# A change to a kernel

A Trainium2 kernel in raw Bass. Each change is traced through the code before it is run; then its result is given, and at the end why.

## The inputs

From the reference program:

~~~python
D_MODEL = 2048
BATCH = 1
SEQ = 256
DEPTH = 1
CHUNK = 64
CONV_WIDTH = D_MODEL
CONV_K = 3
SSM_WIDTH = D_MODEL // 2
SSM_GROUP = 16
SSM_GROUPS = SSM_WIDTH // SSM_GROUP
SSM_STATE = 64
DT_MIN = 0.001
DT_MAX = 0.1
RMS_EPS = 1e-6
_SIZES = (CONV_WIDTH, CONV_WIDTH, CONV_WIDTH, CONV_WIDTH,
          SSM_WIDTH, SSM_WIDTH,
          D_MODEL, D_MODEL)
N_IN = int(sum(_SIZES))
SPLITS = tuple(int(s) for s in np.cumsum(_SIZES)[:-1])
HEAD_DIM = 64
ATTN_WIDTH = D_MODEL // 2
RWKV_WIDTH = D_MODEL - ATTN_WIDTH
N_ATTN_HEADS = ATTN_WIDTH // HEAD_DIM
N_RWKV_HEADS = RWKV_WIDTH // HEAD_DIM
DILATED_PATTERNS = ((128, 1), (512, 4), (2048, 16))
REL_BUCKETS = 32
REL_MAX_DIST = 2048
RWKV_DECAY_RANK = max(32, int(round(1.8 * RWKV_WIDTH ** 0.5 / 32)) * 32)
RWKV_A_RANK = max(32, int(round(1.8 * RWKV_WIDTH ** 0.5 / 32)) * 32)
RWKV_GATE_RANK = max(32, int(round(0.6 * RWKV_WIDTH ** 0.8 / 32)) * 32)
IN_COLS = 3 * ATTN_WIDTH + RWKV_COLS
GN_EPS = 64e-5
def setup_inputs(seed=0):
    out = dict(first_inputs(seed))
    for name, value in second_inputs(seed + 1).items():
        if name != "x":
            out[name + "_2"] = value
    return out
def setup_inputs(seed=0):
    import zlib
    import numpy as np
    out = dict(_drawn_inputs(seed))
    spreads = {}
    factors = {'norm_g': 4.303,
     'a_re': 64.0,
     'a_im': 64.0,
     'log_dt': 64.0,
     'b_re': 64.0,
     'b_im': 64.0,
     'c_re': 64.0,
     'c_im': 64.0,
     'b_glu': 64.0,
     'rwkv_w_up_2': 2.884,
     'rwkv_a0_2': 3.196,
     'rwkv_k_k_2': 28.604,
     'rwkv_ln_w_2': 2.88,
     'rwkv_ln_b_2': 7.432}
    for name, (base, spread) in spreads.items():
        noise = np.random.default_rng([zlib.crc32(name.encode()), seed]).standard_normal(out[name].shape)
        drawn = base * np.exp(spread * noise) if base else spread * noise
        out[name] = __import__('jax').numpy.asarray(drawn.astype(out[name].dtype))
    for name, factor in factors.items():
        out[name] = (out[name] * factor).astype(out[name].dtype)
    return out
~~~

## The kernel

This version passes the check below. Parts that the changes do not touch are left out, as marked.

~~~python
import math
from contextlib import ExitStack
import numpy as np
import concourse.bass as bass
from concourse import mybir
F32 = mybir.dt.float32
F32R = mybir.dt.float32r
BF16 = mybir.dt.bfloat16
ALU = mybir.AluOpType
ACT = mybir.ActivationFunctionType
AX = mybir.AxisListType
P = 128
L = 256
D = 2048
KB = D // P
# ... lines 16 to 24 left out
CH = 64
NCH = L // CH
# ... lines 27 to 49 left out
PCOLS = {}
# ... lines 51 to 58 left out
CCOLS = {}
# ... lines 60 to 77 left out
class Links:
# ... lines 79 to 90 left out
    def done(self, turns):
        assert self.k == self.per, f"the loop's body has {self.k} links"
        self.base, self.k, self.i = self.turned + self.per * turns, 0, None
def hybrid_kernel(nc, wmain, wdown, bst_dram, cst_dram, par_dram, const_dram, x_dram, lora_dram,
                  gup_dram, bias_dram, out_dram):
    ctx = ExitStack()
    with ctx:
        base = -(-nc.sbuf_base // 64) * 64
        ctx.enter_context(nc.sbuf_tensor("arena", [P, nc.sbuf_usable_end // 4 - base // 4 - 32], F32))
        K = 1024
        def at(name, offset, shape, dtype=F32):
            return nc.alloc_sbuf_tensor_at(name, [P, *shape], dtype, offset=base + offset)
        def sem(name):
            return ctx.enter_context(nc.semaphore(name))
# ... lines 105 to 119 left out
        gg = at("gg", small + 14 * K, [KB])
# ... lines 121 to 156 left out
        sv = {n: wk("s_" + n, 48 + i / 8, [STATE_TILES]) for i, n in enumerate(
            ["dt", "theta", "kk", "t0", "t1", "t2", "abs", "sin", "cos", "er", "den", "lr", "li",
# ... lines 159 to 175 left out
        kr, rr, vr = zr[:, 0:8, :], zr[:, 8:16, :], zr[:, 16:24, :]
        pc = at("chunk_decay", small + 8 * K + 256, [8, NCH])
        gup = wk("g_up", 72, [2, 1024])
        bkc = wk("bk_chunk", 32, [8, 2, CH])
        ga, *grs = (wk(n, o, [2, 8, CH]) for n, o in (("g_a", 88), ("g_r_even", 36), ("g_r_odd", 92)))
        st = wk("stack", 48, [8, 2, CH])
        bkt = wk("bk_tokens", 52, [8, P])
        mat = {n: wk("m_" + n, o, [8, CH]) for n, o in [
            ("n", 96), ("f", 98), ("nt", 40), ("w", 42), ("n2", 44), ("n2t", 46), ("n4", 56),
            ("n4t", 58), ("md", 60)]}
        xv = at("x_chunk", small + 6 * K, [8, CH])
        state = wk("state", 62, [8, CH])
        gsb = [at("out_gate_a", small + 2 * K, [4, L]), wk("out_gate_b", 72, [4, L])]
        gsq, grt = wk("gn_square", 76, [8, CH]), wk("gn_root", 78, [8, CH])
        vt = wk("v_tok", 100, [2, P])
# ... lines 191 to 198 left out
        main = ctx.enter_context(nc.psum_tensor("ps_main", [P, 4, 512], F32))
        aux = ctx.enter_context(nc.psum_tensor("ps_aux", [P, 4, 512], F32))
# ... lines 201 to 205 left out
        def cst(name):
            c, w = CCOLS[name]
            return const[:, c:c + w]
        zero_b, mask_b = cst("zero").bitcast(BF16), cst("inchunk").bitcast(BF16)
# ... lines 210 to 241 left out
        staged, core_mm, core_act, core_dve = sem("staged"), sem("core_mm"), sem("core_act"), sem("core_dve")
        x_half = sem("x_half")
        core_pre, core_start = sem("core_pre"), sem("core_start")
        gn_mm, gn_mean, gn_sq, gn_var, gn_log, gn_root, gn_done = (
            sem(n) for n in ("gn_mm", "gn_mean", "gn_sq", "gn_var", "gn_log", "gn_root", "gn_done"))
# ... lines 247 to 255 left out
        wa_free, x3h_ready = [sem("wa_free0"), sem("wa_free1")], sem("x3h_ready")
        def down_width(u):
            return U if u < 5 else U // 2
        def hrow(h):
            return slice(64 * h, 64 * h + 64)
        GO = 1
        SCAN_BU, SCAN_IN, SCAN_Y = 0, (0, 1, 4, 5), 9
        KINDS = ("za", "v", "cg", "bg", "ga") * 2
        def conv_bank(p):
            return p - p // 5
        def bu_at(t):
            return aux[:, (0, 1, 3, 2)[t], :].rearrange("p (a n) -> p a n", a=2)
# ... lines 268 to 281 stand in the diff
        def heads(banks):
# ... lines 283 to 289 stand in the diff
            while last and k - n >= 0 and order[k - n] in left_out:
                n += 1
            return n
        block = ctx.enter_context(nc.Block())
        @block.sync
        def _(sp):
            for c in (0, 2):
                sp.dma_start(x0[:, 4 * c:4 * c + 4, :], x_dram[:, 4 * c:4 * c + 4, :]).then_inc(x_loaded[c], 16)
# ... lines 298 to 317 left out
            for c, (j0, j1) in enumerate(OUT_PIECES):
# ... lines 319 to 322 left out
        def _(pool):
# ... lines 324 to 332 left out
            def scan_out(i, t):
# ... lines 334 to 343 left out
                nc.gpsimd.tensor_tensor(h[:, t % 2, 1, :], o1[:, 1, :], o2[:, 0, :], ALU.add).then_inc(h_ready, 1)
            def scan_block(i, last=False):
                scan_out(i, 0)
                scan_out(i, 1)
                if not last:
# ... lines 349 to 351 left out
                if not last:
# ... lines 353 to 376 left out
            link.done(SB - 1)
# ... lines 378 to 385 left out
            def add_count(i, s):
                pool.wait_ge(bias_loaded[s], i * 16 + 16)
                nc.gpsimd.tensor_tensor(biasb[:, s, :, :], biasb[:, s, :, :],
                                        cst("lncount").unsqueeze(1).to_broadcast([P, 2, 384]), ALU.add)\
# ... lines 390 to 404 left out
        def _(act):
            def split_hi(n, width=U):
# ... lines 407 to 410 left out
                nc.scalar.activation(whi[:, s, 0:width], raw[:, s, 0:width], ACT.Copy).then_inc(hi_ready, 1)
# ... lines 412 to 438 left out
            def normal_hi(k):
                j0, j1 = PIECES[k]
                act.wait_ge(xn_ready, k + 1)
                nc.scalar.activation(xh[:, j0:j1, :], x0[:, j0:j1, :], ACT.Copy).then_inc(xhi_ready, 1)
# ... lines 443 to 451 left out
            for b in range(8):
# ... lines 453 to 457 left out
                if b == 3:
                    act.wait_ge(ssq_ready, 1)
                    nc.scalar.activation(tmp[:, 0, :], aux[:, 3, 0:L], ACT.Sqrt, bias=eps0, scale=1.0 / D).then_inc(root_ready, 1)
# ... lines 461 to 466 left out
                drain(ACT.Copy, uraw[:, b, :], bank(At(g0 + b)), At(g0 + b))
            c, w = PCOLS["log_dt"]
            def scan_parameters(b):
# ... lines 470 to 474 left out
                if b == 2:
# ... lines 476 to 480 left out
                    nc.scalar.activation(sv["cos"][:, :], sv["abs"][:, :], ACT.Sin, scale=-SIN_SCALE,
                                         bias=cst("halfpi")).then_inc(s_act, 1)
# ... lines 483 to 491 left out
            def angles(i):
                c, _ = CCOLS["iota"]
# ... lines 494 to 497 left out
            def trig(i):
# ... lines 499 to 502 left out
                nc.scalar.activation(cosi[:, :, :], cosi[:, :, :], ACT.Sin, scale=-SIN_SCALE,
                                     bias=cst("halfpi")).then_inc(trig_ready, 1)
            n0, g0 = UNIT0["conv"], BLOCK0["conv"]
            def conv(i, i0, last=False):
                for p, kind in enumerate(KINDS):
# ... lines 508 to 523 left out
                    elif kind == "v":
                        finished(n + 1)
                        act.wait_ge(bank_free[(g.c - 3) % 4], At(g.c - 3, 8, i).turns(4, 1))
                        drain(ACT.Copy, vbuf, bank(g), g)
# ... lines 528 to 557 left out
            for b in range(16):
                split_hi(At(n0 + 2 * b + 3))
                split_hi(At(n0 + 2 * b + 4))
                if b in (2, 4, 6, 8):
# ... lines 562 to 564 left out
                    nc.scalar.activation(ybh[:, j:j + 2, :], ug[:, j:j + 2, :], ACT.Copy).then_inc(ybh_ready, 1)
# ... lines 566 to 574 left out
            for b in range(16):
                split_hi(At(n0 + b + 3))
                act.wait_ge(f_ready, b + 1)
                nc.scalar.activation(mh[:, b, :], f[:, b % 2, :], ACT.Copy).then_inc(mh_ready, 1)
# ... lines 579 to 588 left out
            def root(src, dst, scale, eps="eps"):
                nc.scalar.activation(dst, src, ACT.Sqrt, bias=cst(eps), scale=scale).then_inc(norm_root, 1)
            n0 = UNIT0["lora"]
            for b in range(3):
                split_hi(At(n0 + 2 * b + 3))
                split_hi(At(n0 + 2 * b + 4))
                if b == 0:
                    act.wait_ge(ms_ready, 1)
                    nc.scalar.activation(tmp[:, 0, :], tmp[:, 1, :], ACT.Sqrt).then_inc(norm_root, 1)
                    root(aux[:, 3, 0:L], sq[:, 1, :], 1.0 / D)
# ... lines 599 to 606 left out
            for b in range(24):
                split_hi(At(n0 + 2 * b + 3))
                split_hi(At(n0 + 2 * b + 4))
                if b < 8:
                    act.wait_ge(up_mm, b + 1)
                    nc.scalar.activation(sw[:, b, :], aux[:, b % 2, 0:L], ACT.Sigmoid, bias=par_c("w0", b))
                    nc.scalar.activation(aa[:, b, :], aux[:, 2 + b % 2, 0:L], ACT.Sigmoid, bias=par_c("a0", b))\
                        .then_inc(up_act, 1)
                if 1 <= b <= 8:
                    j = b - 1
                    act.wait_ge(rkv_out, j + 1)
                    nc.scalar.activation(bb[:, j, :], kr[:, j, :], ACT.Copy, scale=par_c("k_k", j))
                    nc.scalar.activation(rs[:, j, :], kr[:, j, :], ACT.Square, scale=par_c("k_k", j)).then_inc(kk_ready, 1)
                if b in (9, 10):
                    act.wait_ge(up_act, 8)
                    act.wait_ge(affine_par, 1)
                    for j in range(4 * b - 36, 4 * b - 32):
                        ins = nc.scalar.activation(ba[:, j, :], aa[:, j, :], ACT.Identity, bias=gg[:, j:j + 1],
# ... lines 625 to 632 left out
                if b == 13:
                    act.wait_ge(kk_clamped, 1)
                    nc.scalar.activation(rs[:, :, :], rs[:, :, :], ACT.Ln).then_inc(act_log, 1)
# ... lines 636 to 639 left out
                if b in (17, 18):
                    act.wait_ge(kk_unit, 1)
                    act.wait_ge(rkv_out, 16)
                    for j in range(4 * b - 68, 4 * b - 64):
                        ins = nc.scalar.activation(rs[:, j, :], rr[:, j, :], ACT.Copy, scale=par_c("r_k", j))
                    ins.then_inc(rk_ready, 1)
            def aux_all(lo_, hi_):
                return aux[:, lo_:hi_, :].rearrange("p b n -> p (b n)").rearrange("p (j n) -> p j n", n=L)
            def exps(p):
                for h in range(2):
                    act.wait_ge(max_ready, 2 * p + h + 1)
                    for q, w in enumerate((slice(0, P), slice(P, 384))):
# ... lines 652 to 654 left out
            def values(p):
# ... lines 656 to 658 left out
                nc.scalar.activation(vt[:, :, :].rearrange("p b n -> p (b n)"), aux[:, 2 + p % 2, L:2 * L], ACT.Copy)\
                    .then_inc(vt_sb, 1)
            def probs(p):
# ... lines 662 to 664 left out
                for h in range(2):
                    ins = nc.scalar.activation(pt[:, h, :], aux[:, h, 0:384], ACT.Copy)
# ... lines 667 to 682 left out
            def wout_hi():
                split_hi(At(n0 + first[0] + 3))
                first[0] += 1
            def out_gate(c):
                act.wait_ge(gu_mm, 4 * (c // 2) + 4)
                half = gsb[c // 2]
                nc.scalar.activation(half[:, 2 * (c % 2):2 * (c % 2) + 2, :].rearrange("p j n -> p (j n)"),
                                     main[:, c % 2, :], ACT.Copy).then_inc(gate_sb, 1)
            def gate_weight():
                act.wait_ge(gate_mixed, 1)
                for j in range(8):
                    g = gsb[j // 4][:, j % 4, :]
                    nc.scalar.activation(g, g, ACT.Copy, scale=par_c("ln_w", j))
            def toks(i):
                return slice(i * CH, (i + 1) * CH)
            def square(i):
                act.wait_ge(gn_mean, i + 1)
# ... lines 700 to 706 stand in the diff
                act.wait_ge(gn_log, i + 1)
                nc.scalar.activation(grt[:, :, :], grt[:, :, :], ACT.Exp, scale=-0.5).then_inc(gn_root, 1)
            def rwkv_high(i, t):
                act.wait_ge(gn_done, i + 1)
                nc.scalar.activation(rwh[:, :, t], vr[:, :, t], ACT.Copy).then_inc(rwh_ready, 1)
            out_gate(0)
            out_gate(1)
# ... lines 714 to 716 left out
            def core(i, last):
                def copy(name, dst):
                    act.wait_ge(core_mm, i * len(MM) + MM[name] + GO)
                    nc.scalar.activation(dst[:, :, :].rearrange("p j n -> p (j n)"), heads(OUT[name]), ACT.Copy)\
                        .then_inc(core_act, 1)
                def exchanged(name, dst):
                    act.wait_ge(core_mm, i * len(MM) + MM[name] + GO)
                    for h in range(2):
# ... lines 725 to 731 stand in the diff
                    ins = nc.scalar.activation(st[hrow(1 - h), :, h, :], heads(OUT["vt"])[hrow(1 - h), :]
                                               .rearrange("p (j n) -> p j n", n=CH), ACT.Copy)
                ins.then_inc(core_act, 1)
# ... lines 735 to 742 stand in the diff
                ins.then_inc(core_act, 1)
# ... lines 744 to 751 stand in the diff
                else:
                    gate_weight()
                copy("mt", mat["n2"])
                act.wait_ge(core_mm, i * len(MM) + MM["sa"] + GO)
                nc.scalar.activation(st[hrow(1), :, 1, :], heads(OUT["sa"])[hrow(1), :].rearrange("p (j n) -> p j n", n=CH),
                                     ACT.Copy).then_inc(core_act, 1)
                if last:
                    act.wait_ge(staged, NCH)
                    rwkv_high(1, slice(0, 2 * CH))
                    rwkv_high(2, toks(2))
# ... lines 762 to 779 stand in the diff
                g = At(BLOCK0["woutb"] + j)
                act.wait_ge(bank_free[g.c % 4], g.turns(4, 1))
                nc.scalar.activation(x3h[:, j, :], x[:, j, :], ACT.Copy, scale=par_c("norm2", j)).then_inc(x3h_ready, 1)
                nc.scalar.activation(sq[:, j % 2, :], x[:, j, :], ACT.Square).then_inc(sq_ready, 1)
            for b in range(KB):
                split_hi(At(n0 + b + 3))
                if b:
# ... lines 787 to 789 left out
            def ffn(i):
                for b in range(4):
                    split_hi(At(n0 + 2 * b + 3, 8, i))
                    split_hi(At(n0 + 2 * b + 4, 8, i))
                    if b == 0 and i is None:
                        act.wait_ge(norm_sum, 2)
                        root(aux[:, 3, 0:L], tmp[:, 0, :], 1.0 / D)
# ... lines 797 to 802 left out
            def down(i, c=0, last=False):
                for b in range(4):
                    for u in range(6):
                        if not (last and 6 * b + u + 3 >= 24):
# ... lines 807 to 811 left out
                    ins = nc.scalar.activation(xj, xj, ACT.Copy, scale=par_c("final2", j))
                    if last and b == 3:
# ... lines 814 to 818 left out
            root(aux[:, 3, 0:L], tmp[:, 0, :], 1.0 / D)
        @block.vector
        def _(dve):
# ... lines 822 to 831 left out
            def bank(g):
                return main[:, g.c % 4, 0:L]
# ... lines 834 to 873 left out
            def squares_sum(c):
                dve.wait_ge(xsq_ready, c + 1)
                V.tensor_tensor(xsq[0][:, :, :], xsq[0][:, :, :], xsq[2 - c % 2][:, :, :], ALU.add).then_inc(xsq_taken, 1)
# ... lines 877 to 891 left out
            for b in range(8):
# ... lines 893 to 895 left out
                if b == 1:
                    squares_sum(2)
                    squares_sum(3)
                    V.tensor_tensor(xsq[0][:, 0:2, :], xsq[0][:, 0:2, :], xsq[0][:, 2:4, :], ALU.add).then_inc(xsq_summed, 1)
# ... lines 900 to 924 left out
                    link(V.scalar_tensor_tensor(s["t1"], s["kk"], -PI_B, s["t0"], ALU.mult, ALU.add))
# ... lines 926 to 932 left out
                    link(V.tensor_tensor(s["t1"], rho[:, :], s["sin"], ALU.mult))
# ... lines 934 to 955 left out
            def scan_in(i, t):
# ... lines 957 to 971 left out
                V.tensor_tensor_scan(g[:, 1, :], r, g[:, 1, :], 0.0, ALU.mult, ALU.add).then_inc(gs_ready, 1)
# ... lines 973 to 1044 left out
            for b in range(16):
# ... lines 1046 to 1050 left out
                V.tensor_tensor(f[:, b % 2, :], tmp[:, 0, :], sga[:, b, :], ALU.add).then_inc(f_ready, 1)
# ... lines 1052 to 1054 left out
            c1, _ = PCOLS["final_g"]
            c2, _ = PCOLS["norm1"]
# ... lines 1057 to 1078 left out
            def wide(name, j0=0, n=8):
                c, _ = PCOLS[name]
# ... lines 1081 to 1105 left out
            c, _ = CCOLS["inchunk"]
            inchunk = const[:, c:c + L]
            c, _ = PCOLS["k_a"]
            V.tensor_scalar(gg[:, 0:8], par[:, c:c + 8], -1.0, 1.0, ALU.mult, ALU.add).then_inc(affine_par, 1)
            for b in range(24):
# ... lines 1111 to 1115 left out
                V.scalar_tensor_tensor(zr[:, b, :], tmp[:, 0, :], par_c("mix_rkv", b), zs[:, 1:L + 1],
                                       ALU.mult, ALU.add).then_inc(rkv_out, 1)
                dve.wait_ge(rkv_out, b + 1)
                if b in (8, 9):
                    dve.wait_ge(up_act, 8)
                    for j in range(4 * b - 32, 4 * b - 28):
                        ins = V.tensor_tensor_scan(br[:, j, :], inchunk, sw[:, j, :], 0.0, ALU.mult, ALU.add)
# ... lines 1123 to 1127 left out
                if b == 12:
                    dve.wait_ge(head_mm, 1)
                    for c in range(4):
                        ins = V.tensor_scalar(rs[:, 2 * c:2 * c + 2, :].rearrange("p j n -> p (j n)"), aux[:, c, :], 1e-24, None,
# ... lines 1132 to 1148 left out
                if b == 20:
                    link(V.tensor_copy(pc[:, :, :], br[:, :, :].rearrange("p j (c t) -> p j c t", t=CH)[:, :, :, CH - 1]))
# ... lines 1151 to 1156 left out
            def stage(i):
                t = tokens(i)
                for h in range(2):
                    V.tensor_copy(bkc[hrow(h), :, h, :], bb[hrow(h), :, t])
                    ins = V.tensor_copy(bkc[hrow(h), :, 1 - h, :], kr[hrow(h), :, t])
                ins.then_inc(staged, 1)
            def tokens(i):
                return slice(i * CH, (i + 1) * CH) if isinstance(i, int) else bass.ds(i * CH, CH)
            def scores(p):
# ... lines 1166 to 1168 left out
                for h in range(2):
                    dve.wait_ge(bias_ready, p + 1)
                    dve.wait_ge(sc_mm, p + 1)
                    V.scalar_tensor_tensor(eb[:, h, :], main[:, 2 + h, 0:384], -ATTN_SCALE, biasb[:, r, h, :],
# ... lines 1173 to 1184 left out
            def outputs(p):
                dve.wait_ge(o_mm, p + 1)
                o = aux[:, 2 + p % 2, 0:L]
# ... lines 1188 to 1190 left out
            for b in range(24):
# ... lines 1192 to 1196 left out
                V.tensor_tensor(qkv[:, 3 * (s % 2) + c, :], main[:, b % 2, 0:L], rstd[:, :], ALU.mult).then_inc(qk_free[b % 2], 1)
                if b in (0, 1):
                    dve.wait_ge(head_mm, 2)
                    for c2 in range(2 * b, 2 * b + 2):
                        ins = V.tensor_tensor(sw[:, 2 * c2:2 * c2 + 2, :].rearrange("p j n -> p (j n)"), aux[:, c2, :],
                                              vr[:, 2 * c2:2 * c2 + 2, :].rearrange("p j n -> p (j n)"), ALU.mult)
# ... lines 1203 to 1210 left out
            def mask(name, h):
                c, w = CCOLS[name]
                if h is None:
                    return const[:, c:c + w].unsqueeze(1).to_broadcast([P, 8, w])
                return const[hrow(h), c:c + w].unsqueeze(1).to_broadcast([64, 8, w])
            def flat(t):
                return t[:, :, :].rearrange("p j n -> p (j n)")
            def by_head(banks):
                return heads(banks).rearrange("p (j n) -> p j n", n=CH)
            def masked_products(h, banks, r):
                cm, _ = CCOLS["maskg"]
                both = banks.rearrange("p b (j n) -> p (b j) n", n=P)
# ... lines 1223 to 1232 stand in the diff
                return V.tensor_tensor(mat["f"][:, :, :], by_head(banks), mask("moff", None), ALU.mult)
            cm, _ = CCOLS["eye64"]
            eye = const[:, cm:cm + CH].unsqueeze(1).to_broadcast([P, 8, CH])
            stage(0)
            scores(PAIRS - 1)
            outputs(PAIRS - 2)
            normalise(PAIRS - 1)
            dve.wait_ge(core_pre, 1)
            masked_products(0, main[:, 0:2, :], grs[0]).then_inc(gr_taken, 1)
            dve.wait_ge(core_pre, 2)
            link(masked_products(1, main[:, 2:4, :], grs[0]))
            outputs(PAIRS - 1)
            link(V.memset(state[:, :, :], 0.0))
# ... lines 1246 to 1252 stand in the diff
                for j in range(4 * c, 4 * c + 4):
                    ins = V.scalar_tensor_tensor(sw[:, j, :], sw[:, j, :], par_c("ln_b", j), gsb[c][:, j % 4, :],
# ... lines 1255 to 1273 stand in the diff
                return V.tensor_tensor(rwl[:, :, t], vr[:, :, t], rwh[:, :, t].bitcast(F32), ALU.subtract)
            n0 = UNIT0["wouta"]
            taken, added = [0], [0]
            def wout_lo():
                split_lo(At(n0 + taken[0] + 3))
                taken[0] += 1
            def wout_add():
                j = added[0]
                link(V.scalar_tensor_tensor(x[:, j, :], x[:, j, :], par_c("final_g", j), rstd2[:, :], ALU.mult, ALU.mult))
                dve.wait_ge(unit_used, n0 + j + 1)
                V.tensor_tensor(x[:, j, :], x[:, j, :], main[:, j % 2, 0:L], ALU.add).then_inc(wa_free[j % 2], 1)
                added[0] += 1
            def chunk(i, last=False):
                def mm(name):
                    dve.wait_ge(core_mm, i * len(MM) + MM[name] + GO)
                def done(name, ins):
                    ins.then_inc(core_dve, steps(DV, DV_NEXT, name, last))
                    dve.wait_ge(core_dve, i * len(DV) + DV[name])
                def take(name, dst):
                    mm(name)
                    done(name, V.tensor_copy(flat(dst), heads(OUT[name])))
# ... lines 1295 to 1309 stand in the diff
                    mm("bkt")
                    stage(i + 1)
# ... lines 1312 to 1362 stand in the diff
            def x3_lo(j):
                dve.wait_ge(x3h_ready, j + 1)
                V.scalar_tensor_tensor(blk(x3l, j), blk(x, j), par_c("norm2", j), blk(x3h, j).bitcast(F32),
                                       ALU.mult, ALU.subtract).then_inc(in_ready, 1)
            def x3_sum(j, b):
                dve.wait_ge(sq_ready, j + (KB + 1))
                link(V.tensor_tensor(acc[:, 0, :], acc[:, 0, :], sq[:, b % 2, :], ALU.add))
            n0, g0 = UNIT0["woutb"], BLOCK0["woutb"]
            for b in range(KB):
# ... lines 1372 to 1374 left out
                evac(V.tensor_tensor(x[:, b, :], x[:, b, :], bank(g), ALU.add), g)
# ... lines 1376 to 1404 left out
            link.done(FB // 2 - 1)
            link(V.memset(acc[:, 0, :], 0.0))
            n0, g0 = UNIT0["down"], BLOCK0["down"]
            def down(i, c=0, last=False):
                for b in range(4):
                    for u in range(6):
                        if not (last and 6 * b + u + 3 >= 24):
# ... lines 1412 to 1416 left out
                    V.tensor_tensor(xj, xj, bank(g), ALU.add).then_inc(res_ready, 1)
                    dve.wait_ge(res_ready, j + (KB + 1))
                    dve.wait_ge(sq_ready, j + (2 * KB + 1))
                    if last and b == 3:
                        break
                    evac(V.tensor_tensor(acc[:, 0, :], acc[:, 0, :], sq[:, 0, :], ALU.add), g)
                    dve.wait_ge(bank_free[g.c % 4], g.turns(4, 1))
                    if last and b == 2:
# ... lines 1425 to 1435 left out
        def _(pe):
            for counted in (h_used, vt_mm, core_mm):
                pe.sem_inc(counted, GO)
            def unit(n, out, xs_, kb0, kbs, first, last, split=None):
# ... lines 1440 to 1442 left out
                for kk in range(kbs):
# ... lines 1444 to 1449 left out
                    ins = nc.tensor.matmul(out, wlo[:, s, w], high[:, k, :], start=False, stop=(last and kk == kbs - 1))
                ins.then_inc(unit_used, 1)
            def bank(g):
                return main[:, g.c % 4, 0:L]
# ... lines 1454 to 1462 left out
            def half_rows(b):
                for h in range(2):
                    nc.tensor.matmul(aux[:, b + h, 0:L], cst("ident")[hrow(h), :], cst("iota")[hrow(h), :], start=True, stop=True)
            n0, g0 = UNIT0["u"], BLOCK0["u"]
            free(At(g0))
            for half in range(2):
                s = half
                pe.wait_ge(lo_ready, half + 1)
                for k in range(8 * half, 8 * half + 8):
# ... lines 1472 to 1654 left out
            cm, _ = CCOLS["eye64"]
            def toks(i):
                return slice(i * CH, (i + 1) * CH)
# ... lines 1658 to 1662 left out
            def by_halves(banks, fn):
                for b in range(2):
                    for h in range(2):
                        c = b ^ h
                        nc.tensor.matmul(banks[hrow(h), c, L * (1 - c):L * (2 - c)], zero_b[hrow(h), :], mask_b[hrow(h), 0:L],
# ... lines 1668 to 1671 left out
            def second_halves(banks, fn):
                for k in range(8):
                    for r in range(2):
                        h, j = 1 - r, (k + 4 * (1 - r)) % 8
                        ins = nc.tensor.matmul(head(banks, j, h), *fn(j, h), start=False, stop=(j % 4 == 3))
                return ins
# ... lines 1678 to 1682 left out
            def with_a_and_r(i, h, banks):
                for j in range(8):
                    ins = nc.tensor.matmul(banks[:, j // 4, (j % 4) * P:(j % 4 + 1) * P],
                                           bkc[hrow(h), j, :, :].rearrange("p a n -> p (a n)"),
                                           abr[hrow(h), :, j, toks(i)], start=True, stop=True)
                return ins
            def a_with_b(i, banks):
                return every_head(banks, lambda j, h: (ba[hrow(h), j, toks(i)], bkc[hrow(h), j, h, :]))
            def gate_block(j):
                cols = slice(j * P, (j + 1) * P)
                out = main[:, j // 2 % 2, (j % 2) * L:(j % 2 + 1) * L]
# ... lines 1694 to 1697 left out
            def sum_heads(src, out):
                nc.tensor.matmul(out.rearrange("p (j n) -> p j n", n=CH), cst("hones"), src, start=True, stop=True)\
                    .then_inc(gn_mm, 1)
# ... lines 1701 to 1711 left out
            with_a_and_r(0, 0, main[:, 0:2, :]).then_inc(core_pre, 1)
            with_a_and_r(0, 1, main[:, 2:4, :]).then_inc(core_pre, 1)
            pair_output(PAIRS - 1)
            a_with_b(0, A).then_inc(core_pre, 1)
# ... lines 1716 to 1720 left out
            blocks = [0]
            def wout(count):
                for _ in range(count):
                    j, k = divmod(blocks[0], 8)
                    s, out, w = (n0 + j) % RING, main[:, j % 2, 0:L], slice(k * P, k * P + P)
                    if k == 0:
                        pe.wait_ge(lo_ready, n0 + j + 1)
                        if j >= 2:
                            pe.wait_ge(wa_free[j % 2], j // 2)
                    nc.tensor.matmul(out, whi[:, s, w], atth[:, k, :], start=(k == 0), stop=False)
                    nc.tensor.matmul(out, whi[:, s, w], attl[:, k, :], start=False, stop=False)
                    ins = nc.tensor.matmul(out, wlo[:, s, w], atth[:, k, :], start=False, stop=(k == 7))
                    if k == 7:
                        ins.then_inc(unit_used, 1)
                    blocks[0] += 1
            for i in range(NCH):
                last = i == NCH - 1
                def dv(name, back=0):
                    pe.wait_ge(core_dve, (i - back) * len(DV) + DV[name])
                def ac(name, back=0):
                    pe.wait_ge(core_act, (i - back) * len(AC) + AC[name])
                def done(name, ins):
                    ins.then_inc(core_mm, steps(MM, MM_NEXT, name, last))
                def prod(name, w, v):
                    done(name, every_head(OUT[name], lambda j, h: (mat[w][hrow(h), j, :], mat[v][hrow(h), j, :])))
                def two(one, other):
                    for (h, j), n in zip(PAIRED, range(16)):
                        for name, w, v in (one, other) if n % 2 else ():
                            for g, c in ((0, PAIRED[n - 1][1]), (1, j)):
                                right = mat[v][hrow(g), c, :] if v else const[hrow(g), cm:cm + CH]
                                ins = nc.tensor.matmul(head(OUT[name], c, 1 - g if name in EXCHANGED else g),
                                                       mat[w][hrow(g), c, :], right, start=True, stop=True)
                            if n == 15:
                                done(name, ins)
# ... lines 1755 to 1812 stand in the diff
                prod("g1", "n4", "n2t")
                if not last:
                    done("g2", with_a_and_r(i + 1, 1, G2))
                else:
                    wout(2)
                dv("g1")
                prod("mt", "md", "n4t")
                if not last:
                    dv("gm0")
                    done("n", a_with_b(i + 1, OUT["n"]))
                    dv("gm1")
                else:
# ... lines 1825 to 1831 stand in the diff
                done("y", by_whole(OUT["y"], lambda j, h: (st[:, j, h, :], grs[i % 2][:, h, j, :])))
                if not last:
                    dv("nf")
                    for j in range(8):
                        for h in range(2):
# ... lines 1837 to 1850 stand in the diff
            for b in range(KB):
                if b < 4 and (g0 + b) % 4 < 2:
                    pe.wait_ge(wa_free[(g0 + b) % 4], KB // 2)
                free(At(g0 + b))
                unit(At(n0 + b), bank(At(g0 + b)), (rwh, rwl), 0, 8, True, True)
            n0, g0 = UNIT0["ffn"], BLOCK0["ffn"]
            for b in range(4):
# ... lines 1858 to 1876 left out
            nc.tensor.matmul(aux[:, 3, 0:L], cst("ones"), acc[:, 0, :], start=True, stop=False)
            pe.wait_ge(sq_ready, 3 * KB)
            nc.tensor.matmul(aux[:, 3, 0:L], cst("ones"), sq[:, 0, :], start=False, stop=True).then_inc(norm_sum, 1)
# ... lines 1880 to 1886 left out
def _stream(w_in, w_out_a, w_glu, w_out_b, w_o, w_in_2, w_out_2, w_gate_up):
    def blk(start, j):
        return slice(start + j * P, start + (j + 1) * P)
    v, bg, cg, za, u, zb, ga, gb = (0, 2048, 4096, 6144, 8192, 9216, 10240, 12288)
# ... lines 1891 to 1895 left out
    for j in range(16):
        for start in (za, v, cg, bg, ga):
# ... lines 1898 to 1918 left out
    for half in range(2):
        for j in range(16):
            out.append(_units(w_out_2, blk(0, j))[half])
# ... lines 1922 to 1933 left out
def _constants():
# ... lines 1935 to 1940 left out
    put("inchunk", np.tile((np.arange(L) % CH > 0).astype(np.float32), (P, 1)))
# ... lines 1942 to 1945 left out
    s, t = n % CH, m % CH
    put("maskg", np.where(m < CH, s < t, s <= t).astype(np.float32))
    n, m = np.arange(CH)[:, None], np.arange(CH)[None, :]
    put("mdiag", np.tile(((m < n) & (m // INV == n // INV)).astype(np.float32), (2, 1)))
    put("mdiagt", np.tile(((m > n) & (m // INV == n // INV)).astype(np.float32), (2, 1)))
    put("moff", np.tile((m // INV < n // INV).astype(np.float32), (2, 1)))
    put("eye64", np.tile(np.eye(CH), (2, 1)))
# ... lines 1953 to 1956 left out
    put("eps", np.full((P, 1), EPS))
# ... lines 1958 to 2019 left out
~~~

## The check

Each version is built for the chip and then run in the instruction-level simulator with its race detector on. The run must end, and the outputs must be finite and agree with the reference within bounds. A version can fail by a data race, a semaphore race, a deadlock, NaN or inf, wrong values, a read of memory that it has not written, or a refusal by the build. The simulator fills memory that was never written with NaN and refuses most reads of bytes that still belong to an earlier tile.

## Change 1, to the kernel above

~~~diff
--- before.py
+++ after.py
@@ -268,14 +268,14 @@
         OUT_PIECES = ((0, 4), (4, 8), (8, 12), (12, 14), (14, 16))
         PIECES = ((0, 2), (2, 4), (4, 8), (8, 12), (12, 16))
         MM = {n: k + 1 for k, n in enumerate(
-            ["n2", "n2t", "vt", "n4", "n4t", "w2", "x", "w4", "n8", "bkt", "w8", "qt", "q", "q2", "md", "g0", "g1",
+            ["n2", "n2t", "vt", "n4", "n4t", "w2", "w4", "n8", "x", "bkt", "w8", "qt", "q", "q2", "md", "g0", "g1",
              "g2", "mt", "n", "sa", "y", "s"])}
         DV = {n: k + 1 for k, n in enumerate(
-            ["n2", "n4", "w2", "w4", "w8", "qt", "t1", "q2", "gm0", "g1", "gm1", "nf", "sa", "w1", "s"])}
-        AC = {n: k + 1 for k, n in enumerate(["n2t", "vt", "n4t", "x", "n8", "bkt", "q", "md", "mt", "sa", "y"])}
+            ["n2", "n4", "w2", "w4", "w8", "qt", "t1", "q2", "gm0", "g1", "gm1", "sa", "nf", "w1", "s"])}
+        AC = {n: k + 1 for k, n in enumerate(["n2t", "vt", "n4t", "n8", "x", "bkt", "q", "md", "mt", "sa", "y"])}
         MM_NEXT, DV_NEXT = ("g0", "g2", "n", "s"), ("gm0", "gm1", "nf", "w1", "s")
         A, B, C = aux[:, 0:2, :], aux[:, 2:4, :], main[:, 2:4, :]
-        OUT = {"n2": A, "n2t": C, "vt": B, "n4": A, "n4t": C, "w2": A, "x": B, "w4": A, "n8": C, "bkt": B, "w8": A,
+        OUT = {"n2": A, "n2t": C, "vt": B, "n4": A, "n4t": C, "w2": B, "x": A, "w4": B, "n8": C, "bkt": B, "w8": C,
                "qt": A, "q": C, "q2": A, "md": C, "g1": C, "mt": C, "n": B, "sa": A, "y": C}
         EXCHANGED = ("n2t", "n4t", "n8", "q", "md")
         G0, G2, S = B, A, aux[:, 2, :]
@@ -283,7 +283,9 @@
             return banks.rearrange("p b n -> p (b n)")[:, L:L + 8 * CH]
         def head(banks, j, h):
             return banks[hrow(h), j // 4, (L + j * CH) % 512:(L + j * CH) % 512 + CH]
-        PART = (4, 4, 4, 2, 2)
+        PART = (4, 4, 3, 2, 3)
+        def first_column(i):
+            return sum(PART[:i])
         def steps(names, left_out, name, last):
             order = list(names)
             k, n = order.index(name), 1
@@ -700,7 +702,7 @@
                 nc.scalar.activation(gsq[:, :, :], vr[:, :, toks(i)], ACT.Square).then_inc(gn_sq, 1)
             def variance(i):
                 act.wait_ge(gn_mm, 2 * i + 2)
-                nc.scalar.activation(grt[:, :, :].rearrange("p j n -> p (j n)"), main[:, 2, :], ACT.Copy).then_inc(gn_var, 1)
+                nc.scalar.activation(grt[:, :, :].rearrange("p j n -> p (j n)"), main[:, (first_column(i + 1) + 1) % 2, :], ACT.Copy).then_inc(gn_var, 1)
             def group_root(i, src):
                 nc.scalar.activation(grt[:, :, :].rearrange("p j n -> p (j n)"), src, ACT.Ln, bias=cst("gneps"),
                                      scale=1.0 / 64).then_inc(gn_log, 1)
@@ -725,7 +727,8 @@
                         ins = nc.scalar.activation(dst[hrow(h), :, :].rearrange("p j n -> p (j n)"),
                                                    heads(OUT[name])[hrow(1 - h), :], ACT.Copy)
                     ins.then_inc(core_act, 1)
-                wout_hi()
+                if i:
+                    wout_hi()
                 exchanged("n2t", mat["n2t"])
                 act.wait_ge(core_mm, i * len(MM) + MM["vt"] + GO)
                 for h in range(2):
@@ -735,8 +738,10 @@
                 if i:
                     square(i - 1)
                 exchanged("n4t", mat["n4t"])
+                if not i:
+                    wout_hi()
+                exchanged("n8", mat["n2"])
                 copy("x", xv)
-                exchanged("n8", mat["n2"])
                 act.wait_ge(core_mm, i * len(MM) + MM["bkt"] + GO)
                 for h in range(2):
                     ins = nc.scalar.activation(bkt[:, 4 * h:4 * h + 4, :].rearrange("p j n -> p (j n)"), OUT["bkt"][:, h, :], ACT.Copy)
@@ -744,8 +749,8 @@
                 if i:
                     variance(i - 1)
                 exchanged("q", mat["n"])
+                wout_hi()
                 exchanged("md", mat["md"])
-                wout_hi()
                 if i:
                     act.wait_ge(gn_var, i)
                     group_root(i - 1, grt[:, :, :].rearrange("p j n -> p (j n)"))
@@ -762,18 +767,18 @@
                 act.wait_ge(core_mm, i * len(MM) + MM["y"] + GO)
                 nc.scalar.activation(vr[:, :, toks(i)], heads(OUT["y"]).rearrange("p (j n) -> p j n", n=CH), ACT.Copy)\
                     .then_inc(core_act, 1)
-                if not last:
-                    wout_hi()
+                for _ in range(PART[i] - 2):
                     wout_hi()
             for i in range(NCH):
                 core(i, i == NCH - 1)
             wout_hi()
+            nc.scalar.activation(gg[:, 0:1], cst("eps"), ACT.Ln)
             square(NCH - 1)
-            nc.scalar.activation(gg[:, 0:1], cst("eps"), ACT.Ln)
+            wout_hi()
             act.wait_ge(gn_mm, 2 * NCH)
             group_root(NCH - 1, aux[:, 2, :])
+            rwkv_high(3, toks(3))
             wout_hi()
-            rwkv_high(3, toks(3))
             assert first[0] == KB
             n0 = UNIT0["woutb"]
             def x3_high(j):
@@ -1223,10 +1228,8 @@
                 m = const[:, cm:cm + P].unsqueeze(1).to_broadcast([P, 8, P])
                 V.tensor_tensor(ga[:, h, :, :], both[:, :, 0:CH], m[:, :, 0:CH], ALU.mult)
                 return V.tensor_tensor(r[:, h, :, :], both[:, :, CH:P], m[:, :, CH:P], ALU.mult)
-            def diagonal_t():
-                for h in range(2):
-                    ins = V.tensor_tensor(mat["nt"][hrow(h), :, :], ga[hrow(h), h, :, :], mask("mdiagt", h), ALU.mult)
-                return ins
+            def diagonal_t(h):
+                return V.tensor_tensor(mat["nt"][hrow(h), :, :], ga[hrow(h), h, :, :], mask("mdiagt", h), ALU.mult)
             def diagonal(banks):
                 return V.tensor_tensor(mat["n"][:, :, :], by_head(banks), mask("mdiag", None), ALU.mult)
             def rest(banks):
@@ -1246,7 +1249,8 @@
             dve.wait_ge(core_pre, 3)
             diagonal(A)
             rest(A)
-            link(diagonal_t())
+            diagonal_t(0)
+            link(diagonal_t(1))
             V.tensor_tensor(mat["w"][:, :, :], mat["nt"][:, :, :], eye, ALU.add).then_inc(core_start, 1)
             def gate_bonus(c):
                 dve.wait_ge(gate_sb, 2 * c + 2)
@@ -1255,19 +1259,21 @@
                                                  ALU.add, ALU.mult)
                 if c:
                     ins.then_inc(gate_mixed, 1)
-            def centre(i):
+            def centre(i, sums):
                 dve.wait_ge(gn_mm, 2 * i + 1)
                 t = vr[:, :, tokens(i)]
-                V.scalar_tensor_tensor(t, aux[:, 3, :].rearrange("p (j n) -> p j n", n=CH), -1.0 / 64, t, ALU.mult, ALU.add)\
+                V.scalar_tensor_tensor(t, sums.rearrange("p (j n) -> p j n", n=CH), -1.0 / 64, t, ALU.mult, ALU.add)\
                     .then_inc(gn_mean, 1)
+            def gated(i):
+                dve.wait_ge(gn_sq, i + 1)
+                for c in range(2):
+                    half = vr[:, 4 * c:4 * c + 4, tokens(i)]
+                    ins = V.tensor_tensor(half, half, gsb[c][:, :, tokens(i)], ALU.mult)
+                link(ins)
             def group_out(i):
                 dve.wait_ge(gn_root, i + 1)
                 t = vr[:, :, tokens(i)]
                 link(V.tensor_tensor(t, t, grt[:, :, :], ALU.mult))
-                for c in range(2):
-                    half = vr[:, 4 * c:4 * c + 4, tokens(i)]
-                    ins = V.tensor_tensor(half, half, gsb[c][:, :, tokens(i)], ALU.mult)
-                link(ins)
                 V.tensor_tensor(t, t, sw[:, :, tokens(i)], ALU.add).then_inc(gn_done, 1)
             def rwkv_low(n, t):
                 dve.wait_ge(rwh_ready, n)
@@ -1295,15 +1301,15 @@
                 def plus(name, dst, old):
                     mm(name)
                     done(name, V.tensor_tensor(flat(dst), flat(old), heads(OUT[name]), ALU.add))
-                if i:
-                    centre(i - 1)
                 take("n2", mat["n2"])
-                if not i:
-                    gate_bonus(0)
-                wout_lo()
                 if i:
                     wout_add()
-                take("n4", mat["n4"])
+                    centre(i - 1, main[:, first_column(i) % 2, :])
+                    take("n4", mat["n4"])
+                else:
+                    gate_bonus(0)
+                    take("n4", mat["n4"])
+                wout_lo()
                 plus("w2", mat["w"], mat["w"])
                 plus("w4", mat["w"], mat["w"])
                 if not last:
@@ -1312,51 +1318,55 @@
                 plus("w8", mat["w"], mat["w"])
                 take("qt", mat["nt"])
                 done("t1", V.tensor_tensor(mat["n2t"][:, :, :], mat["nt"][:, :, :], eye, ALU.add))
+                wout_add()
                 if not i:
                     gate_bonus(1)
                 take("q2", mat["n4"])
                 wout_lo()
-                wout_add()
                 if not last:
                     mm("g0")
                     done("gm0", masked_products(0, G0, grs[(i + 1) % 2]))
                 plus("g1", mat["n4t"], mat["n2t"])
                 if not last:
+                    diagonal_t(0)
                     mm("g2")
                     done("gm1", masked_products(1, G2, grs[(i + 1) % 2]))
-                    diagonal_t()
+                    diagonal_t(1)
                     mm("n")
                     diagonal(OUT["n"])
-                    done("nf", rest(OUT["n"]))
-                else:
-                    group_out(i - 1)
                 mm("sa")
                 done("sa", V.tensor_copy(st[hrow(0), :, 0, :], by_head(OUT["sa"])[hrow(0), :, :]))
                 if not last:
+                    done("nf", rest(OUT["n"]))
                     done("w1", V.tensor_tensor(mat["w"][:, :, :], mat["nt"][:, :, :], eye, ALU.add))
                     if i:
+                        gated(i - 1)
                         group_out(i - 1)
                     mm("s")
                     link(V.tensor_tensor(state[:, :, :], state[:, :, :],
                                          S.rearrange("p (j n) -> p j n", n=CH), ALU.add))
                     done("s", V.tensor_tensor(state[:, :, :], state[:, :, :], pc[:, :, i:i + 1].to_broadcast([P, 8, CH]),
                                               ALU.mult))
-                    wout_lo()
-                    wout_add()
-                    wout_lo()
-                    wout_add()
+                    for _ in range(PART[i] - 2):
+                        wout_add()
+                        wout_lo()
                 else:
+                    gated(i - 1)
+                    group_out(i - 1)
                     rwkv_low(1, slice(0, 2 * CH))
                     rwkv_low(2, tokens(2))
             for i in range(NCH):
                 chunk(i, i == NCH - 1)
-            centre(NCH - 1)
+            wout_add()
+            centre(NCH - 1, aux[:, 3, :])
             wout_lo()
+            gated(NCH - 1)
             wout_add()
+            wout_lo()
             group_out(NCH - 1)
-            wout_lo()
             rwkv_low(3, tokens(3)).then_inc(rwkv_ready, 1)
             wout_add()
+            wout_lo()
             wout_add()
             link(V.memset(acc[:, 0, :], 0.0))
             assert taken[0] == added[0] == KB
@@ -1755,58 +1765,64 @@
                 if i:
                     dv("w1", 1)
                     ac("y", 1)
-                    sum_heads(vr[:, :, toks(i - 1)], aux[:, 3, :])
                 else:
                     pe.wait_ge(core_start, 1)
                 two(("n2", "nt", "n"), ("n2t", "n", "nt"))
                 if i:
                     dv("s", 1)
-                    pe.wait_ge(gn_mean, i)
                 for h, j in PAIRED:
                     ins = nc.tensor.matmul(head(OUT["vt"], j, 1 - h), vr[hrow(h), j, toks(i)], const[hrow(h), cm:cm + CH],
                                            start=True, stop=True)
                 done("vt", ins)
+                if i:
+                    c = first_column(i)
+                    pe.wait_ge(wa_free[c % 2], c // 2)
+                    sum_heads(vr[:, :, toks(i - 1)], main[:, c % 2, :])
                 dv("n2")
                 ac("n2t")
                 two(("n4", "n2t", "n2"), ("n4t", "n2", "n2t"))
                 ac("vt")
+                prod("w2", "n2", "w")
+                dv("n4")
                 by_halves(OUT["x"], lambda j, h: (ba[hrow(h), j, toks(i)], state[hrow(h), j, :])).then_inc(x_half, 1)
-                dv("n4")
-                prod("w2", "n2", "w")
-                pe.wait_ge(x_half, i + 1)
-                done("x", second_halves(OUT["x"], lambda j, h: (ga[hrow(1 - h), h, j, :], st[hrow(1 - h), j, h, :])))
                 ac("n4t")
                 dv("w2")
                 two(("w4", "n4", "w"), ("n8", "n4t", "n4"))
-                ac("x")
+                pe.wait_ge(x_half, i + 1)
+                done("x", second_halves(OUT["x"], lambda j, h: (ga[hrow(1 - h), h, j, :], st[hrow(1 - h), j, h, :])))
+                dv("w4")
                 for j in range(8):
                     ins = nc.tensor.transpose(OUT["bkt"][:, j // 4, (j % 4) * P:(j % 4 + 1) * P],
                                               bkc[:, j, :, :].rearrange("p a n -> p (a n)"), cst("ident"))
                 done("bkt", ins)
                 if not i:
                     pe.wait_ge(gate_sb, 4)
-                wout(2)
+                    wout(2)
+                else:
+                    pe.wait_ge(gn_sq, i)
+                    c = first_column(i) + 1
+                    pe.wait_ge(wa_free[c % 2], c // 2)
+                    sum_heads(gsq[:, :, :], main[:, c % 2, :])
                 ac("n8")
+                prod("w8", "n2", "w")
                 if i:
-                    pe.wait_ge(gn_sq, i)
-                    sum_heads(gsq[:, :, :], main[:, 2, :])
-                dv("w4")
-                prod("w8", "n2", "w")
-                wout(3)
+                    pe.wait_ge(gn_mean, i)
+                wout(4)
                 dv("w8")
+                ac("x")
+                two(("qt", "f", "w"), ("q", "w", "f"))
                 if i:
                     pe.wait_ge(gn_var, i)
-                two(("qt", "f", "w"), ("q", "w", "f"))
-                wout(3)
+                wout(4)
                 dv("qt")
                 ac("q")
                 two(("q2", "nt", "n"), ("md", "w", None))
+                ac("bkt")
                 if not last:
-                    ac("bkt")
                     pe.wait_ge(staged, i + 2)
                     done("g0", with_a_and_r(i + 1, 0, G0))
                 else:
-                    wout(2)
+                    wout(3)
                 dv("t1")
                 dv("q2")
                 ac("md")
@@ -1825,7 +1841,7 @@
                     wout(2)
                 ac("mt")
                 done("sa", every_head(OUT["sa"], lambda j, h: (mat["n2"][hrow(h), j, :], xv[hrow(h), j, :])))
-                wout(3 if not last else 2)
+                wout(3 if not last else 1)
                 dv("sa")
                 ac("sa")
                 by_halves(OUT["y"], lambda j, h: (state[hrow(h), j, :], br[hrow(h), j, toks(i)]))
@@ -1837,14 +1853,15 @@
                             ins = nc.tensor.matmul(S[hrow(h), j * CH:(j + 1) * CH], bkt[:, j, hrow(h)], st[:, j, h, :],
                                                    start=True, stop=True)
                     done("s", ins)
-                    wout(21)
+                    wout(8 * sum(PART[:i + 1]) - blocks[0])
                 assert blocks[0] == 8 * sum(PART[:i + 1])
+            wout(4)
             pe.wait_ge(core_act, NCH * len(AC))
             sum_heads(vr[:, :, toks(NCH - 1)], aux[:, 3, :])
-            wout(6)
+            wout(5)
             pe.wait_ge(gn_sq, NCH)
             sum_heads(gsq[:, :, :], aux[:, 2, :])
-            wout(10)
+            wout(15)
             assert blocks[0] == 8 * KB
             pe.wait_ge(rwkv_ready, 1)
             n0, g0 = UNIT0["woutb"], BLOCK0["woutb"]
~~~

### Trace

1. The hunks, in order.
 - Tables: MM moves `x` after `n8`; DV puts `sa` before `nf`; AC puts `n8` before `x`. OUT becomes w2:B, x:A, w4:B, w8:C. PART becomes (4,4,3,2,3), with a new `first_column`.
 - ACT: `variance` reads main bank `(first_column(i+1)+1)%2`. `wout_hi` calls move, `n8` is copied before `x`, and the tail is reordered.
 - DVE: `diagonal_t(h)` is split, `centre(i, sums)` takes its bank, and `gated` leaves `group_out`. `wout_add`/`wout_lo` move, `nf` follows `sa`, and the tail is reordered.
 - PE: the two sums of chunks 1 to 3 go to main banks 0/1. Core products are reordered, and so are the waits and `wout` counts.

2. Counts. PART sums to 16; the first columns are 0,4,8,11,13.
 - PE chunk 0 does 2+4+4+3, then 32-13=19. Chunk 1 does 4+4+3, then 21. Chunk 2 does 11, then 88-75=13. Chunk 3 does 4+4+3+2+2+1=16, ending at 104=8·13. The tail is 4+5+15=24, total 128, so the asserts hold.
 - `wout_hi`: 4+4+3+2, then three in the tail, 16.
 - `wout_lo`: 4+4+3+2, then three, 16.
 - `wout_add`: chunk 0 has 1+2=3, chunk 1 has 2+2 (7), chunk 2 has 2+1 (10), chunk 3 has 2 (12), the tail 4, so 16.

3. Do semaphore tables match issue order? PE issues vt, n4, n4t, w2, w4, n8, x, bkt, w8: this is MM. `two` increments w4 then n8 at n=15. ACT does n4t, n8, x, bkt, q: this is AC. DVE does gm1, sa, nf, w1, s: this is DV. In the last chunk `steps` for `sa` skips only gm1, giving 2; g1=10 plus 2 makes 12, the index of `sa`. They agree.

4. Bank B (aux 2,3). vt overwrites S and the old n: `dv("s", 1)` covers both DVE readers. w2 over vt: `ac("vt")`. w4 over w2: `dv("w2")`. bkt over w4: the new `dv("w4")` stands before the transposes. g0 over bkt: `ac("bkt")`, now unconditional. n over g0: `dv("gm0")`. S over n: `rest` now reads n later, but `dv("nf")` still precedes S. In chunk 0, `core_start` comes after `outputs(PAIRS - 1)`.

5. Bank A (aux 0,1). x's first half over n4: `dv("n4")`. Does anything clear x's written bits between the halves? w4 goes to B and n8 to C, so no `start=True` lands in A. qt over x: `ac("x")` before `two(("qt"...))`. q2 over qt: `dv("qt")`. g2 over q2: `dv("q2")`. sa over G2: `dv("gm1")`.

6. Bank C (main 2,3). n8 over n4t: `ac("n4t")`. w8 over n8: `ac("n8")`. q over w8: `dv("w8")`. md over q: `ac("q")`. g1 over md: `ac("md")`. The old bank 2 variance sum is gone, so the `gn_var` wait no longer needs to guard q.

7. The new sum banks. Chunk 1, c=4: the mean sum writes bank 0 after `wa_free[0] >= 2` (columns 0 and 2, added in chunk 0). The square sum writes bank 1 after `wa_free[1] >= 2`, needing column 3, which DVE adds right after `take("n2")`. Chunk 2: c=8, `wa_free[0] >= 4`, then `wa_free[1] >= 4` with column 7. Chunk 3: c=11, `wa_free[1] >= 5` (1,3,5,7,9), then bank 0 at 6 with column 10. Can `wout` overwrite a sum still being read? `pe.wait_ge(gn_mean, i)` precedes the first block of column c, and `gn_var` precedes the second four; column c+1 starts only after those eight. Reader banks match: `first_column(i) % 2` and, for `variance(i-1)`, `(first_column(i)+1) % 2`. Each sum is 512 fp32, one bank.

8. Is there a cycle around the sums? In chunk i PE issues the mean sum before `dv("n2")`. DVE takes n2, adds c-1, whose blocks ended in the previous chunk, centres, then takes n4. ACT's `square` comes after vt and waits for `gn_mean`. PE waits `gn_sq` only after bkt. ACT `variance` precedes q, and PE's `gn_var` wait follows q's issue. Each need points backwards.

9. `wout_add` after t1 needs column c finished: PE's second `wout(4)` makes 8 blocks (10 in chunk 0) before `dv("qt")`, and t1 is not needed for it. ACT's second `wout_hi`, after q, likewise finds column c reachable. RING's value is left out. If a split waits for the unit four back, chunk 0 needs unit 0 for the second `wout_lo`, and `wout_add` has already waited for it; later splits follow the add of the matching column. The old chunk 0 put `wout_lo` for unit 3 before n4, ahead of any `wout`, so a ring of 3 is excluded.

10. In chunk 0 `wout_hi` moved after n4t, while DVE's `wout_lo` sits after n4 and before w2. n4t needs only dv n2 and ac n2t, so ACT reaches it. Column 3's lo half is the first `wout_lo`, well ahead of PE's column 3.

11. `gated` waits for `gn_sq`, no longer for `gn_root`. Who orders it after `gate_weight` scales gsb? `gate_weight` is in ACT's chunk 0, and `square(0)` in ACT's chunk 1; the Trainium skill says ScalarE's queue is strict FIFO, and the increment fires at completion of `square`. `gn_sq` also means the square has read vr. The product `(t*gate)*root + sw` equals the old one. `link(ins)` follows the gates, and another `link` follows the root multiply.

12. Does grt get overwritten early? `variance(i-1)` follows bkt of chunk i, after PE's `dv("s", 1)`, and s follows `group_out(i-2)` on DVE. Closed.

13. mat buffers. `diagonal_t(0)` writes nt before gm1; its matmul reader q2 is complete, since `take("q2")` waited, and DVE's t1 read completed. It reads ga half 0 after gm0's self wait. `diagonal_t(1)` reads half 1 after gm1's. w1 reads nt after the `sa` and `nf` self waits. `rest` writes f after qt/q used it. ACT writes n8 to n2 after w2 and n4 were read, as PE issued them before n8. y needs st, state, br and grs[i%2], none written by `nf`.

14. Removing `gn_mean` before vt: vt reads vr at toks(i), centre writes toks(i-1), disjoint. The state read by x is ordered by `dv("s", 1)`. The `st` halves read by x come through `ac("vt")`.

15. Last chunk. ACT's `rwkv_high(2)` waits `gn_done` 3 before the y copy; DVE does `group_out(2)` after sa, which needs only mt from ACT and PE's sa. No loop.

16. Tail. PE `wout(4)` on column 13 needs `wa_free[1] >= 6`, with column 11 added in chunk 3. The mean sum goes to aux 3 after all core_act, so bkt has been read. `wout(5)` finishes 13 and opens 14, needing `wa_free[0] >= 7`: DVE adds 12 first. ACT: hi(13), square, hi(14) needing at most column 13, which PE finishes without `gn_sq`. DVE: centre, lo(13), gated, add 13, lo(14), group_out; `gn_root` needs PE's square sum, behind `wout(5)` and `gn_sq` 4. Then `rwkv_high`, hi(15), add 14, lo(15), add 15. Column 15 needs `wa_free[1] >= 7`, column 13's add. It drains.

17. Weighing. No printed line gives a fault. The riskiest access is the square sum of chunks 1 to 3 in a bank shared with the output product; `pe.wait_ge(wa_free[c % 2], c // 2)` and `pe.wait_ge(gn_var, i)` close it. What remains is the unseen ring and DMA code. The forecast is a pass.

Verdict before the run: it passes the check (chance of passing: 87 in 100).

### Result

The version passed the check. It also gave the right result on a Trainium2 chip.

## Why change 1 passed

A near version failed with a data race:

~~~text
PsumBankConflict: PSUM bank conflict (core 0): PE WRITE(ps_main) and the earlier Activation READ(ps_main) both use PSUM bank 2, partitions 64-95, and nothing orders them: the earlier instruction is Activation instruction #807 and engine PE is only synchronized with Activation instructions through #806.
Prior Instruction I-2164 : ACT Activation wait:S[core_mm]>=23 out=[dt.float32@rkv_119_set+4096:[[6144, 128], [256, 8], [1, 64]]] in=[dt.float32@ps_main_set+1280:[[2048, 128], [1, 512]], 0, 1, 0] func=ActivationFunctionType.Copy  update:S[core_act]++1
[cut]
~~~

From that version to this one:

~~~diff
--- before.py
+++ after.py
@@ -1765,4 +1765,5 @@
                 if i:
                     dv("w1", 1)
+                    ac("y", 1)
                 else:
                     pe.wait_ge(core_start, 1)
@@ -1775,5 +1776,4 @@
                 done("vt", ins)
                 if i:
-                    ac("y", 1)
                     c = first_column(i)
                     pe.wait_ge(wa_free[c % 2], c // 2)
~~~

The place most easily broken is the first product of chunks 1 to 3. `two(("n2", "nt", "n"), ("n2t", "n", "nt"))` writes `OUT["n2t"]`, which is C, main banks 2 and 3. C also holds the previous chunk's `y`, which ScalarE reads with `heads(OUT["y"])`. The guard is `ac("y", 1)` before `two`. `dv("w1", 1)` does not cover that read, because the last product that VectorE waits for before `w1` is PE's `sa`, which comes before `y`.

The change removes the `sum_heads` line directly behind this wait and moves the sum past `vt`, so the wait looks as if it belonged to the sum. The near version moved it there. Its message names the ScalarE read waiting `S[core_mm]>=23`. In chunk 0 that is `MM["y"]` = 22 plus `GO` = 1, the copy of `y` into `vr`. PE was synchronized only through #806, and the copy is #807. The PE write is not named; it is likely the first `n2t` product, since `vt` goes to aux.

The deciding rule comes from the message and the PSUM skill page: two engines on one bank and quadrant must be ordered. That page says the chip does not arbitrate such a collision, raises an error, and can spoil the data read. The near version on a chip: not run. This version gave the right result in both runs.

The trace in hindsight. The forecast rested mainly on steps 4 to 8, but step 6 lists the overwrites of C from n8 to g1 and leaves out `n2t` over the previous `y`, the write that `ac("y", 1)` protects. Step 17 named the shared square sum as the riskiest access instead; its waits do hold. Step 9 rested on the unseen value of RING and on the left-out body of the split; the pass settles that doubt for the simulator, and the chip run gave the right result.

To carry over. When a change moves the product that stands right behind a semaphore wait, list every later PSUM write that the wait also covers, up to its new place. Include the first write of the next loop trip over a bank that another engine read last in the trip before.
